# A change to a kernel

A Trainium2 kernel in raw Bass. Each change is traced through the code before it is run; then its result is given, and at the end why.

## The inputs

From the reference program:

~~~python
D_MODEL = 1024
BATCH = 1
SEQ = 512
DEPTH = 1
DEC_BATCH = 8
DEC_SEQ = 4
PAST_LEN = 2048
PAGE_SIZE = 128
D_MIX = D_MODEL
NSA_WIDTH = D_MIX // 2
GM_WIDTH = D_MIX - NSA_WIDTH
HEAD_DIM = 64
N_HEADS = NSA_WIDTH // HEAD_DIM
N_KV = 2
HPG = N_HEADS // N_KV
KV_WIDTH = N_KV * HEAD_DIM
L_BLK = 64
N_SEL = 16
WINDOW = 512
WIN_QBLK = 128
SEL_QBLK = 16
CMP_HIDDEN = 2 * HEAD_DIM
GM_DIM = 64
GM_GROUPS = GM_WIDTH // GM_DIM
CHUNK = 128
N_EGROUPS = 4
EXPERTS_PER_GROUP = 4
N_EXPERTS = N_EGROUPS * EXPERTS_PER_GROUP
TOP_K = 2
EXPERT_HIDDEN = 512
N_PROJ = NSA_WIDTH + 6 * KV_WIDTH + 3 * N_HEADS + 2 * GM_WIDTH
EPS = 1e-6
NEG_INF = -1e30
kernel_name = 'hymba_gmlp_nsa_hmoe_step'
~~~

The reference program's inputs, by name, type and shape:

~~~text
x_prompt: float32 [1, 512, 1024]
x_sample: float32 [8, 4, 1024]
cache_cmp_kv: float32 [1, 160, 128, 2, 2, 64]
cache_sel_kv: float32 [1, 160, 128, 2, 2, 64]
state_win_kv: float32 [1, 8, 512, 2, 2, 64]
page_table: int32 [8, 16]
norm1_g: float32 [1, 1024]
w_in: float32 [1, 1024, 2328]
pe_cmp: float32 [1, 2, 64, 64]
w_cmp1: float32 [1, 2, 4096, 128]
w_cmp2: float32 [1, 2, 128, 64]
gm_ln_g: float32 [1, 8, 64]
gm_ln_b: float32 [1, 8, 64]
w_spatial: float32 [1, 8, 128, 128]
b_spatial: float32 [1, 8, 128]
out_norm_g: float32 [1, 1024]
w_out: float32 [1, 1024, 1024]
norm2_g: float32 [1, 1024]
w_router_group: float32 [1, 1024, 4]
b_router_group: float32 [1, 4]
w_router_expert: float32 [1, 1024, 16]
b_router_expert: float32 [1, 16]
w_gate_e: float32 [1, 16, 1024, 512]
w_up_e: float32 [1, 16, 1024, 512]
w_down_e: float32 [1, 16, 512, 1024]
final_norm_g: float32 [1024]
~~~

## The kernel

This version passes the check below. Parts that the changes do not touch are left out, as marked.

~~~python
from contextlib import ExitStack
import numpy as np
import concourse.bass as bass
from concourse import mybir
F32 = mybir.dt.float32
I32 = mybir.dt.int32
U32 = mybir.dt.uint32
ALU = mybir.AluOpType
ACT = mybir.ActivationFunctionType
AX = mybir.AxisListType.X
P = 128
D = 1024
KD = D // P
SEQ = 512
NB, NT = 8, 4
NS = NB * NT
TOK = SEQ + NS
PT = SEQ // P
TILES = PT + 1
ROWS = [P] * PT + [NS]
H, HD, G, HPG = 8, 64, 2, 4
PAST, PAGE, L = 2048, 128, 64
PAGES = PAST // PAGE
BLKS = PAST // L
# ... lines 25 to 32 left out
WIN_SLOT = (4, 5, 4, 5, 4)
WIN_AT = (0, 0, 0, 0, 1024)
SEL_SLOT = (2, 3, 5, 4)
NPROJ = 2328
E, EH = 16, 512
FE = EH // P
CAP = 128
PASSES = -(-TOK // CAP)
# ... lines 41 to 46 stand in the diff
SELW = PAST + CURW
WINW = WIN + CURW
C_ID, C_ONE, C_TRI, C_HS = 0, 128, 256, 384
C_SG = 512
C_SO = C_SG + 256
# ... lines 52 to 54 left out
C_PM = C_PB + PT * 64
C_SB = C_PM + PT * 64
C_VM = C_SB + BLKS
C_WS = C_VM + H
C_IE = C_WS + NS
C_VT = C_IE + E
C_OF = C_VT + TILES
# ... lines 62 to 64 left out
C_ND = C_WB + WIN
def slopes():
    return np.exp2(-np.arange(1, H + 1, dtype=np.float64))
def constants():
# ... lines 69 to 72 left out
    c[:, C_TRI:C_TRI + P] = p[:, None] <= p[None, :]
# ... lines 74 to 78 left out
    for hf in range(2):
        token = (hf * HALF + b) * NT + t
        for r in range(P):
            c[token[r], C_SG + hf * P + r] = 1
            c[r, C_SO + (hf * H + head[r]) * NS + token[r]] = 1
# ... lines 84 to 86 left out
    for i in range(PT):
        for hh in range(H):
            at = i * 64 + hh * PBLK
            dist = (i * P + p)[:, None] - ((np.arange(PBLK) + 1) * L - 1)[None, :]
            c[:, C_PB + at:C_PB + at + PBLK] = np.where(dist >= 0, slopes()[hh] * dist, BIG)
# ... lines 92 to 95 left out
    q = np.arange(NS)
    c[:NS, C_WS:C_WS + NS] = (q[:, None] // NT == q // NT) & (q[:, None] <= q)
    c[:, C_IE:C_IE + E] = np.arange(E)
    for i in range(TILES):
        c[:ROWS[i], C_VT + i] = 1
# ... lines 101 to 104 left out
    c[:, C_CU:C_CU + NS] = np.where(mine & (back >= 0), slope[:, None] * back, BIG)
    dist = now[:, None] - (PAST - WIN + np.arange(WIN))
    c[:, C_WB:C_WB + WIN] = np.where(dist <= WIN, slope[:, None] * dist, BIG)
    j = np.arange(SEQ)
    back = p[:, None] - (j[None, :] - (SEQ - P))
    alibi = np.stack([np.where(back >= 0, s * back, BIG) for s in slopes()], 1).astype(np.float32)
    i = np.arange(BLKS)
    earlier = (i[None, :] < i[:, None]).astype(np.float32).reshape(1, -1)
    return c, alibi, np.repeat(earlier, P, 0)
def hybrid_layer(nc, t, o):
# ... lines 115 to 121 stand in the diff
        sems = {}
        def sem(name):
            if name not in sems:
                sems[name] = ctx.enter_context(nc.semaphore(name))
            return sems[name]
# ... lines 127 to 134 left out
        tabs = sb("tabs", [P, 4096])
        work = sb("work", [P, 3072])
        cst = sb("cst", [P, C_ND])
        gates = sb("gates", [P, TILES, 24])
        qbd = sb("qbd", [P, NB, 32])
        kcs = sb("kcs", [P, NB * BLKS])
# ... lines 141 to 143 left out
        pe = sb("pe", [P, 2, 32])
        peb = sb("peb", [P, 2])
        vec = sb("vec", [P, 2 * KD])
        pages = sb("pages", [1, P], I32)
        small = sb("small", [P, 160])
# ... lines 149 to 156 stand in the diff
        pb = [ctx.enter_context(nc.psum_tensor(f"pb{i}", [P, 512], F32)) for i in range(8)]
        ident = cst[:, C_ID:C_ID + P]
        ones = cst[:, C_ONE:C_ONE + P]
        xT = xr[:, 0:KD * TOK].rearrange("p (k n) -> p k n", k=KD)
        sq = [(ugr, vnr)[k // 4][:, (k % 4) * TOK:(k % 4 + 1) * TOK] for k in range(KD)]
# ... lines 162 to 164 left out
        rb = work[0:1, 2048:2048 + TOK]
        rtok = rt[:, 352:352 + TILES]
        rsq = rt[:, 357:357 + TILES]
        pacc = work[:, 0:256].rearrange("p (c n) -> p c n", c=2)
        w1 = ring[:, 0:2, :].rearrange("p s (l h) -> p s l h", h=P)
        hc = work[:, 0:1024].rearrange("p (c n) -> p c n", c=2)
        xp = ring[:, 4, 0:1024].rearrange("p (i c l n) -> p c i l n", i=PT, c=2, l=32)
        stg = work[:, 2048:3072].rearrange("p (s n) -> p s n", s=2)
        stk = work[:, 2048:3072].rearrange("p (s n) -> p s n", s=4)
        hp = small[:, 0:32].rearrange("p (c n) -> p c n", c=2)
        hrep = small[:, 32:96]
        lng = tabs[:, 0:512]
        lnb = tabs[:, 512:1024]
        wst = tabs[:, 1024:2048].rearrange("p (g n) -> p g n", g=GM)
        lsq = tabs[:, 2048:2560]
        wss = tabs[0:NS, 2560:2816].rearrange("p (g n) -> p g n", g=GM)
        bst = tabs[:, 2816:2824]
        bss = tabs[0:NS, 2824:2832]
        lst = tabs[:, 2832:2872]
# ... lines 184 to 186 left out
        ptwin = work[:, 0:512].rearrange("p (c n) -> p c n", c=4)
        ptcs = work[0:32, 512:640]
        ptcw = work[0:32, 640:768]
        ptc = [work[32 * (hf + 1):32 * (hf + 2), 768:896] for hf in range(2)]
        rank = work[:, 1024:2048].rearrange("p (a b) -> p a b", a=BLKS)
        earlier = work[:, 2048:3072]
        sb3 = [work[:, 512 * k:512 * (k + 1)] for k in range(3)]
        pts = [work[:, 1536 + 512 * k:2048 + 512 * k] for k in range(2)]
        alibi = tabs[:, :].rearrange("p (h n) -> p h n", h=H)
        pcT = rt[0:64, 0:128]
        oT = work[:, 2560:3072]
        mixT = [work[:, 1024 * k:1024 * (k + 1)].rearrange("p (c n) -> p c n", c=KD) for k in range(2)]
        x2 = xr[:, :].rearrange("p (i n) -> p i n", i=TILES)
        g2 = tabs[:, 0:1024]
        h2 = [tabs[:, 1024 * (1 + k):1024 * (2 + k)] for k in range(2)]
        h2T = tabs[:, 3072:4096].rearrange("p (c n) -> p c n", c=KD)
        wr = work[:, 2048:2208].rearrange("p (c n) -> p c n", c=KD)
        br = work[:, 2208:2228]
        xe = [ugr[:, 1024 * k:1024 * (k + 1)] for k in range(2)]
        xeT = [vnr[:, 1024 * k:1024 * (k + 1)].rearrange("p (c n) -> p c n", c=KD) for k in range(2)]
        kvf = kvn[:, :, :].rearrange("p i n -> p (i n)")
        ye = [kvf[:, 1024 * k:1024 * (k + 1)] for k in range(2)]
# ... lines 209 to 214 left out
        def after(eng, name, value):
            if not isinstance(value, int) or value > 0:
                eng.wait_ge(sem(name), value)
        def expert_units(b, first, eng, last):
            def unit(e, half, par):
                return e, b * E + e, par, b * (E // 2) + half
            first(*unit(0, 0, 0))
            first(*unit(1, 0, 1))
            last(*unit(0, 0, 0))
            first(*unit(2, 1, 0))
            last(*unit(1, 0, 1))
            with eng.Fori(1, E // 2 - 1) as m:
                first(*unit(2 * m + 1, m, 1))
                last(*unit(2 * m, m, 0))
                first(*unit(2 * m + 2, m + 1, 0))
                last(*unit(2 * m + 1, m, 1))
            first(*unit(E - 1, E // 2 - 1, 1))
# ... lines 232 to 235 left out
        def load_pages(eng, first, count, table, dst, name, at_once):
            def turn(j):
                for k in range(at_once):
                    page = eng.value_load(pages[0:1, bass.ds(j + first + k, 1)], min_val=0, max_val=NPOOL - 1)
                    eng.dma_start(dst[:, bass.ds(j * 256 + k * 256, 256)],
                                  table[bass.ds(page, 1), :, :].rearrange("o p n -> (o p) n")
# ... lines 242 to 248 left out
        units = [(i, br_, hh) for i in range(PT) for br_ in range(2) for hh in range(H)]
        CHUNKS = [range(0, 32), range(32, 64)]
        def compressed_at(*lags):
            at = {}
            for i in range(PT):
                for stage, lag in enumerate(lags):
# ... lines 255 to 260 left out
        def _(sp):
            def load(dst, src, name):
                sp.dma_start(dst, src).then_inc(sem(name), 16)
            def w_in(nb):
                a, b = CUT[nb]
                dst = ring[:, WIN_SLOT[nb], WIN_AT[nb]:WIN_AT[nb] + KD * (b - a)].rearrange("p (k n) -> p k n", k=KD)
                load(dst, t["w_in"][:, a:b].rearrange("(k p) n -> p k n", p=P), "win_in%d" % (nb % 2))
            cmp_dst = ring[:, 2:4, :].rearrange("p s n -> p (s n)")
            load(xr[:, 0:KD * TOK], t["xT"], "x_in")
            load(cst[:, :], t["consts"], "cst_in")
# ... lines 271 to 277 left out
            sp.wait_ge(sem("pages_in"), 16)
            load_pages(sp, 0, PAGES, t["cmp_pages"], cmp_dst, "cmp_in_sp", 4)
            w_in(BLK_U)
            load(lng, t["ln_g"].to_broadcast([P, 512]), "gm_in")
            load(lnb, t["ln_b"].to_broadcast([P, 512]), "gm_in")
            load(tabs[:, 1024:2048], t["ws_t"], "gm_in")
            load(tabs[0:NS, 2560:2816], t["ws_s"], "gm_in")
            load(bst, t["bs_t"], "gm_in")
            load(bss, t["bs_s"], "gm_in")
            for s in range(1, 4):
                sp.wait_ge(sem("proj_done"), TILES * s)
                w_in(s + 1)
                sp.wait_ge(sem("cmp_mm"), 2 * s)
                first = 32 * s
                load_pages(sp, first, PAGES, t["cmp_pages"], cmp_dst, "cmp_in_sp", 4)
                if s == 3:
                    rest = 2 * PAGES - PAGES - LATE
                    load_pages(sp, first + 2 * PAGES - rest, rest, t["cmp_pages"],
                               cmp_dst[:, (2 * PAGES - rest) * 256:], "cmp_in_sp", rest)
            def selected(hf):
                for q in range(0, HALF, 2):
                    if hf == 0:
                        if q == 0:
                            sp.wait_ge(sem("cmp_mm"), 8)
                        else:
                            sp.wait_ge(sem("proj_done"), TILES * 4)
                    elif q == 0:
                        sp.wait_ge(sem("samp_pv"), 1)
                    load_pages(sp, PAGES * (hf * HALF + q), PAGES, t["sel_pages"], ring[:, SEL_SLOT[q], :],
                               "sel_in%d" % q, 4)
                    if q == 0:
# ... lines 309 to 315 stand in the diff
            load(earlier, t["earlier"], "earlier_in")
            sp.wait_ge(sem("gm_done"), 1)
            load(tabs[:, :], t["alibi"], "alibi_in")
            selected(1)
            sp.wait_ge(sem("earlier_free"), 2)
            load(earlier, t["earlier"], "earlier_in")
            sp.wait_ge(sem("samp_pv"), 2)
            load(ring[:, 0:2, :].rearrange("p s n -> p (s n)").rearrange("p (k n) -> p k n", k=KD),
                 t["w_out"].rearrange("(k p) n -> p k n", p=P), "wout_in")
            for i in range(TILES):
                load(x2[0:ROWS[i], i, :], t["x"][i * P:i * P + ROWS[i], :], "xnat_in")
            sp.wait_ge(sem("attn_done"), 1)
            load(wr, t["w_router"], "router_in")
            load(br, t["b_router"].to_broadcast([P, 20]), "router_in")
            load(g2, t["g2"].to_broadcast([P, D]), "router_in")
            def slab(name, e):
                if isinstance(e, int):
                    return t[name][e]
                return t[name][bass.ds(e, 1), :, :].rearrange("o p n -> (o p) n")
            def gate(e, n, par, turn):
                after(sp, "g_mm", n - 1)
                load(ring[:, WG[par], :], slab("w_gate", e), "wg_in%d" % par)
            def up(e, n, par, turn):
                after(sp, "u_mm", n - 1)
                load(ring[:, WU[par], :], slab("w_up", e), "wu_in%d" % par)
            def gate_up(e, n, par, turn):
                gate(e, n, par, turn)
                up(e, n, par, turn)
            def down(e, n, par, turn):
                after(sp, "y_mm", 2 * n - 2)
                load(ring[:, WD[par], :], slab("w_down", e), "wd_in%d" % par)
# ... lines 347 to 349 left out
            sp.wait_ge(sem("out_mm"), 2 * TILES)
# ... lines 351 to 353 left out
            with sp.Fori(1, E // 2 - 1) as m:
# ... lines 355 to 361 left out
            sp.wait_ge(sem("flag_ready"), 1)
            more = sp.value_load(ints[0:1, 80:81], min_val=0, max_val=1)
            with sp.If(more != 0):
                with sp.Fori(1, PASSES) as b:
                    expert_units(b, gate_up, sp, down)
            sp.wait_ge(sem("y_all"), 1)
            load(gf, t["gf"].to_broadcast([P, D]), "gf_in")
            for i in range(TILES):
                sp.wait_ge(sem("out_ready"), i + 1)
                dst = o[0][i * P:(i + 1) * P, :] if i < PT else o[1]
                sp.dma_start(dst, yg[2 * i][0:ROWS[i], :]).then_inc(sem("stored"), 16)
            sp.wait_ge(sem("stored"), 16 * TILES)
        @block.tensor
        def _(te):
            def mm(out, lhsT, rhs, start=True, stop=True):
                return nc.tensor.matmul(out, lhsT, rhs, start=start, stop=stop)
            te.wait_ge(sem("cst_in"), 16)
            for k in range(KD):
                te.wait_ge(sem("sq_ready"), k + 1)
                for n in range(2):
                    ins = mm(pb[4 + n][:, 0:272], ones, sq[k][:, 272 * n:272 * (n + 1)], k == 0, k == KD - 1)
            ins.then_inc(sem("ss_mm"), 1)
            def position_bias():
                te.wait_ge(sem("pacc_ready"), 1)
                for c in range(2):
                    ins = mm(pb[7][:, c:c + 1], pacc[:, c, :], ones[:, 0:1])
                ins.then_inc(sem("peb_mm"), 1)
                te.wait_ge(sem("peb_ready"), 1)
            def compress(s):
# ... lines 391 to 396 left out
                if last:
                    te.wait_ge(sem("turn_out"), 2 * TILES)
                    count += PT
# ... lines 400 to 489 left out
            def sampled(hf):
# ... lines 491 to 513 left out
                mm(pb[7][:, 32:64], cst[:, C_HS:C_HS + P], small[:, 96:128]).then_inc(sem("imp_mm"), 1)
# ... lines 515 to 550 left out
            def prompt_compressed(i, stage):
# ... lines 552 to 563 left out
                else:
                    te.wait_ge(sem("pct_out"), i + 1)
                    mm(pb[4][:, :], pcT, vcp[:, :]).then_inc(sem("pcv_mm"), 1)
            def scores(u):
# ... lines 568 to 573 left out
                mm(pb[u % 2][:, 0:n], qT[r, h, i * P:i * P + P], kt[r, 0:n]).then_inc(sem("score_mm"), 1)
# ... lines 575 to 582 left out
            def values(u):
# ... lines 584 to 593 left out
                col = 128 + 256 * b + 64 * (hh // HPG)
# ... lines 595 to 625 left out
            for hh in range(H):
                for hf in range(2):
                    at = C_SO + (hf * H + hh) * NS
                    ins = mm(pb[0][0:NS, 64 * hh:64 * hh + 64], cst[:, at:at + NS], osm[:, hf, :], hf == 0, hf == 1)
            ins.then_inc(sem("osamp_mm"), 1)
            def mix_turn(i):
# ... lines 632 to 634 left out
                rows = ROWS[i]
# ... lines 636 to 641 left out
            def out_product(i):
                te.wait_ge(sem("mixT_ready"), 8 * (i + 1))
                te.wait_ge(sem("wout_in"), 16)
                for n in range(2):
# ... lines 646 to 648 left out
                    for k in range(KD):
                        ins = mm(pb[4 + j % 3][0:ROWS[i], :], mixT[i % 2][:, k, 0:ROWS[i]],
                                 wo[:, k, W * n:W * n + W], k == 0, k == KD - 1)
                    ins.then_inc(sem("out_mm"), 1)
            def turn_normed(i):
                rows = ROWS[i]
# ... lines 655 to 661 left out
            def router(i):
                rows = ROWS[i]
# ... lines 664 to 666 left out
                for k in range(KD):
                    ins = mm(pb[7][0:rows, 0:20], h2T[:, k, 0:rows], wr[:, k, :], k == 0, k == KD - 1)
# ... lines 669 to 676 left out
                    out_product(i - 1)
                if 2 <= i < TILES + 2:
                    turn_normed(i - 2)
            te.wait_ge(sem("x2_ready"), 2 * TILES)
# ... lines 681 to 693 stand in the diff
                for k in range(KD):
                    ins = nc.tensor.transpose(pb[k // 4][:, P * (k % 4):P * (k % 4) + CAP],
                                              xe[par][0:CAP, P * k:P * k + P], ident[0:CAP, 0:CAP])
                ins.then_inc(sem("xt_mm"), 1)
                te.wait_ge(sem("xt_ready"), 2 * n + 2)
                after(te, "h_ready", n)
                for slots, bank, weights, done in ((WG, 2, "wg_in", "g_mm"), (WU, 3, "wu_in", "u_mm")):
                    te.wait_ge(sem(weights + "%d" % par), 16 * (turn + 1))
                    wv = ring[:, slots[par], :].rearrange("p (k f) -> p k f", k=KD)
                    for f in range(FE):
                        for k in range(KD):
                            ins = mm(pb[bank][:, CAP * f:CAP * f + CAP], wv[:, k, P * f:P * f + P],
                                     xeT[par][:, k, 0:CAP], k == 0, k == KD - 1)
                    ins.then_inc(sem(done), 1)
            def down(e, n, par, turn):
                te.wait_ge(sem("h_ready"), n + 1)
                te.wait_ge(sem("wd_in%d" % par), 16 * (turn + 1))
                after(te, "y_out", 2 * n)
                wv = ring[:, WD[par], :].rearrange("p (f n) -> p f n", f=FE)
                for c in range(2):
                    for f in range(FE):
                        ins = mm(pb[4 + c][0:CAP, :], he[par][:, f, 0:CAP], wv[:, f, W * c:W * c + W], f == 0, f == FE - 1)
                    ins.then_inc(sem("y_mm"), 1)
            expert_units(0, gate_up, te, down)
# ... lines 718 to 723 stand in the diff
        def _(act):
            A = nc.scalar.activation
            act.wait_ge(sem("x_in"), 16)
            for k in range(KD):
# ... lines 728 to 744 left out
            def projected(n):
                nb, i = divmod(n, TILES)
                rows = ROWS[i]
# ... lines 748 to 786 left out
            for i in range(TILES):
                A(ov[0:ROWS[i], i, :], ug[0:ROWS[i], i, :], ACT.Square,
                  accum_out=rt[0:ROWS[i], 362 + i:363 + i]).then_inc(sem("mix_sq"), 1)
            block_of(BLK_KC)
            compress(3)
            for c in range(2):
                A(hp[:, c, :].rearrange("p (g i b) -> p i g b", g=G, i=PT),
                  pb[6 + c][:, 128:144].rearrange("p (i g b) -> p i g b", g=G, i=PT), ACT.Gelu_apprx_tanh,
# ... lines 795 to 800 left out
            for n in range(2):
                ins = nc.scalar.copy(kvn[32 + 32 * n:64 + 32 * n, PT, :], pb[7][32 * n:32 * n + 32, :])
# ... lines 803 to 824 left out
            def exponentials(u):
# ... lines 826 to 830 left out
                A(sb3[u % 3][:, 0:n], sb3[u % 3][:, 0:n], ACT.Exp, scale=-1.0, bias=rt[:, 128 + u % 4:129 + u % 4],
                  accum_out=rt[:, 136 + 8 * (u // H % 2) + hh:137 + 8 * (u // H % 2) + hh]).then_inc(sem("probs"), 1)
# ... lines 833 to 849 left out
            act.wait_ge(sem("attn_done"), 1)
            for i in range(TILES):
                if i == PT:
                    act.wait_ge(sem("osamp_mm"), 1)
                    nc.scalar.copy(ov[0:NS, PT, :], pb[0][0:NS, :]).then_inc(sem("osamp_out"), 1)
                    act.wait_ge(sem("osamp_out"), 1)
                act.wait_ge(sem("mix_sq"), TILES + i)
                A(work[0:ROWS[i], 2560:3072], ov[0:ROWS[i], i, :], ACT.Square,
                  accum_out=rt[0:ROWS[i], 367 + i:368 + i]).then_inc(sem("mix_sq"), 1)
            act.wait_ge(sem("recip"), 3)
            A(rt[:, 362:372], rt[:, 362:372], ACT.Sqrt).then_inc(sem("rstd"), 1)
# ... lines 861 to 867 left out
            def norm_of(i):
                for n in range(2):
                    act.wait_ge(sem("x2_ready"), 2 * i + n + 1)
                    after(act, "x2_sq", 2 * i + n)
                    A(work[0:ROWS[i], 2560:3072], x2[0:ROWS[i], i, W * n:W * n + W], ACT.Square,
                      accum_out=small[0:ROWS[i], 16 + 2 * i + n:17 + 2 * i + n]).then_inc(sem("x2_sq"), 1)
                act.wait_ge(sem("recip"), 4 + i)
                A(small[:, 48 + i:49 + i], small[:, 48 + i:49 + i], ACT.Sqrt).then_inc(sem("rstd"), 1)
            def rows_turned(i):
                act.wait_ge(sem("h2_turned"), i + 1)
                after(act, "logit_mm", i)
                nc.scalar.copy(h2T[:, 0:4, 0:ROWS[i]],
                               pb[2][:, :].rearrange("p (k n) -> p k n", k=4)[:, :, 0:ROWS[i]]).then_inc(sem("h2T_ready"), 1)
# ... lines 881 to 887 left out
            act.wait_ge(sem("rt_shifted"), 1)
            A(rt[:, 220:240], rt[:, 220:240], ACT.Exp).then_inc(sem("rt_exp"), 1)
            act.wait_ge(sem("rt_shifted"), 2)
            A(rt[:, 260:265], rt[:, 260:265], ACT.Exp).then_inc(sem("rt_exp"), 1)
            def turn_silu(e, n, par, turn):
                act.wait_ge(sem("xt_mm"), n + 1)
# ... lines 894 to 898 left out
                A(sg[par][:, :, 0:CAP], pb[2][:, 0:FE * CAP].rearrange("p (f n) -> p f n", f=FE), ACT.Silu).then_inc(sem("silu"), 1)
            def y_out(e, n, par, turn):
                act.wait_ge(sem("y_mm"), 2 * n + 1)
                after(act, "y_stored%d" % par, 16 * turn)
                nc.scalar.copy(ye[par][0:CAP, 0:512], pb[4][0:CAP, :]).then_inc(sem("y_out"), 1)
# ... lines 904 to 909 left out
            for i in range(TILES + 1):
                if i < TILES:
                    act.wait_ge(sem("x3_ready"), i + 1)
                    A(yg[2 * i + 1][0:ROWS[i], :], x2[0:ROWS[i], i, :], ACT.Square,
                      accum_out=small[0:ROWS[i], 32 + i:33 + i]).then_inc(sem("x3_sq"), 1)
# ... lines 915 to 918 left out
        def _(dve):
            V = nc.vector
            chain = [0]
            def link(ins):
                chain[0] += 1
                ins.then_inc(sem("dve_step"), 1)
                dve.wait_ge(sem("dve_step"), chain[0])
# ... lines 926 to 941 left out
            dve.sem_inc(sem("rs_ready"), 1)
# ... lines 943 to 952 left out
            dve.sem_inc(sem("pacc_ready"), 1)
            def turned(t):
# ... lines 955 to 973 left out
                if t == TILES - 1:
# ... lines 975 to 981 left out
                    dve.sem_inc(sem("qbd_ready"), 1)
# ... lines 983 to 1010 left out
            dve.sem_inc(sem("vn_ready"), 1)
# ... lines 1012 to 1024 left out
            dve.sem_inc(sem("gm_done"), 1)
# ... lines 1026 to 1034 left out
            V.tensor_copy(kcs[:, :], pb[6][:, 0:256]).then_inc(sem("comp_ready"), 1)
# ... lines 1036 to 1046 left out
            dve.sem_inc(sem("gate_ready"), 1)
            dve.sem_inc(sem("earlier_free"), 1)
# ... lines 1049 to 1055 left out
            def sampled(hf):
# ... lines 1057 to 1063 left out
                ttr(pc, pb[5][:, 0:32], cst[:, C_SB:C_SB + BLKS], mc).then_inc(sem("samp_biased"), 1)
# ... lines 1065 to 1129 left out
            def compressed(i, stage):
# ... lines 1131 to 1133 left out
                if stage == 0:
                    dve.wait_ge(sem("pcs_mm"), i + 1)
                    for g in range(G):
                        at = C_PB + 64 * i + 32 * g
                        ins = V.tensor_tensor(x[:, 32 * g:32 * g + 32], (pb[4], pb[7])[g][:, 32 * g:32 * g + 32],
                                              cst[:, at:at + 32], ALU.add)
                    link(ins)
                    link(V.tensor_reduce(mx, x3, AX, ALU.min))
                    V.tensor_tensor(x3, x3, mx[:, :, None].to_broadcast([P, H, PBLK]), ALU.subtract
                                    ).then_inc(sem("pcx_ready"), 1)
                elif stage == 1:
                    dve.wait_ge(sem("pce_ready"), i + 1)
                    link(V.tensor_reduce(sm, x3, AX, ALU.add))
                    link(V.reciprocal(sm, sm))
                    link(V.tensor_tensor(sm, sm, gates[:, i, 0:8], ALU.mult))
                    link(V.tensor_tensor(x, x, cst[:, C_PM + 64 * i:C_PM + 64 * i + 64], ALU.mult))
                    V.tensor_tensor(x3, x3, sm[:, :, None].to_broadcast([P, H, PBLK]), ALU.mult
                                    ).then_inc(sem("pcp_ready"), 1)
                else:
# ... lines 1153 to 1155 left out
                    V.tensor_copy(rt[0:64, 0:128], pb[7][0:64, 0:128]).then_inc(sem("pct_out"), 1)
            def combine(pair):
# ... lines 1158 to 1162 left out
                ri = rt[:, 152:160]
                link(V.reciprocal(ri, rt[:, at:at + 8]))
# ... lines 1165 to 1187 left out
            dve.sem_inc(sem("earlier_free"), 1)
# ... lines 1189 to 1191 left out
            dve.sem_inc(sem("attn_done"), 1)
            dve.wait_ge(sem("mix_sq"), 2 * TILES)
            rs = rt[:, 362:372]
# ... lines 1195 to 1197 left out
            for i in range(TILES):
                rows = ROWS[i]
                for m in range(2):
                    v = (ov, ug)[m][0:rows, i, :]
                    ins = V.tensor_scalar(v, v, rt[0:rows, 367 - 5 * m + i:368 - 5 * m + i], None, ALU.mult)
                    if m == 0:
                        link(ins)
                ins.then_inc(sem("mix_ready"), 1)
            dve.wait_ge(sem("xnat_in"), 16 * TILES)
# ... lines 1207 to 1212 stand in the diff
                    dve.wait_ge(sem("out_mm"), 2 * i + n + 1)
                    v = x2[0:rows, i, W * n:W * n + W]
                    V.tensor_tensor(v, pb[4 + (2 * i + n) % 3][0:rows, :], v, ALU.add).then_inc(sem("x2_ready"), 1)
                dve.wait_ge(sem("x2_sq"), 2 * i + 2)
# ... lines 1217 to 1227 left out
            def routed(i):
                rows = ROWS[i]
                dve.wait_ge(sem("h2_turned"), i + 1)
                after(dve, "logit_mm", i)
# ... lines 1232 to 1234 left out
                V.tensor_tensor(lg[0:rows, i, :], pb[7][0:rows, 0:20], br[0:rows, :], ALU.add
# ... lines 1236 to 1241 left out
            dve.wait_ge(sem("logit_out"), TILES)
            def b3(x, n):
                return x[:, :, None].to_broadcast([P, TILES, n])
            def col(a):
# ... lines 1246 to 1324 stand in the diff
            dve.wait_ge(sem("flag_ready"), 1)
            def turn_mult(e, n, par, turn):
                dve.wait_ge(sem("xt_mm"), n + 1)
                after(dve, "u_mm", n - 1)
                V.tensor_copy(xeT[par][:, 4:8, 0:CAP], pb[1][:, :].rearrange("p (k n) -> p k n", k=4)[:, :, 0:CAP]
# ... lines 1330 to 1332 left out
                after(dve, "y_mm", 2 * n - 2)
                V.tensor_tensor(he[par][:, :, 0:CAP], sg[par][:, :, 0:CAP], pb[3][:, 0:FE * CAP].rearrange("p (f n) -> p f n", f=FE), ALU.mult
                                ).then_inc(sem("h_ready"), 1)
            def y_out(e, n, par, turn):
                dve.wait_ge(sem("y_mm"), 2 * n + 2)
                after(dve, "y_stored%d" % par, 16 * turn)
                V.tensor_copy(ye[par][0:CAP, 512:1024], pb[5][0:CAP, :]).then_inc(sem("y_out"), 1)
# ... lines 1340 to 1345 stand in the diff
            def combined_rows(i):
                rows = ROWS[i]
                dve.wait_ge(sem("yg_in%d" % i), 32)
                for k in range(2):
# ... lines 1350 to 1360 left out
            def last_norm(i):
                rows = ROWS[i]
# ... lines 1363 to 1370 left out
                    mean_square(i - 1)
                    last_norm(i - 1)
        @block.gpsimd
        def _(po):
# ... lines 1375 to 1383 stand in the diff
                after(po, "cmp_mm", 2 * s)
                load_pages(po, 32 * s + PAGES, PAGES, t["cmp_pages"], cmp_dst[:, PAGES * 256:], "cmp_in_po", 4)
            po.wait_ge(sem("vn_ready"), 1)
            po.dma_start(o[8], vn[0:NS, PT, :]).then_inc(sem("gmv_out"), 16)
            po.wait_ge(sem("cmp_mm"), 6)
            for i in range(TILES):
                rows = ROWS[i]
                first = PAGES + 3 * i
                load_pages(po, 96 + first, 3, t["cmp_pages"], cmp_dst[:, first * 256:], "cmp_in_po", 3)
                po.wait_ge(sem("proj_out"), BLK_KC * TILES + i + 1)
                dst = o[2][i * P:i * P + P] if i < PT else o[3]
                po.dma_start(dst, stk[0:rows, i % 4, :]).then_inc(sem("kvc_first" if i == 0 else "kvc_out"), 16)
# ... lines 1396 to 1399 left out
            for i in range(TILES):
                rows = ROWS[i]
                dst = o[4][i * P:i * P + P] if i < PT else o[5]
                po.dma_start(dst, kvn[0:rows, i, 0:256]).then_inc(sem("kv_out"), 16)
                po.wait_ge(sem("proj_out"), BLK_KW * TILES + i + 1)
                dst = o[6][i * P:i * P + P] if i < PT else o[7]
                po.dma_start(dst, kvn[0:rows, i, 256:512]).then_inc(sem("kv_out"), 16)
# ... lines 1407 to 1439 stand in the diff
                    nc.gpsimd.tensor_copy(ints[0:CAP, 82 + par:83 + par], slot_tokens[0:CAP, bass.ds(b * E + e, 1)])
                    po.drain()
                    po.indirect_dma_start(xe[par][0:CAP, :], None, scratch_h2,
                                          bass.IndirectOffsetOnAxis(ints[0:CAP, 82 + par:83 + par].bitcast(U32), 0),
# ... lines 1444 to 1453 stand in the diff
                gather(2, 0)
                y_store(0, 0)
                with po.Fori(1, E // 2 - 1) as m:
                    gather(2 * m + 1, 1)
                    y_store(2 * m - 1, 1)
                    gather(2 * m + 2, 0)
                    y_store(2 * m, 0)
                gather(E - 1, 1)
                for e in range(E - 3, E):
                    y_store(e, e % 2)
            def results(table, column, name):
                last_row = po.to_reg(table.shape[0] - 1)
                for i in range(TILES):
                    for k in range(2):
                        at = column + 5 * k + i
                        po.indirect_dma_start(
                            yg[2 * i + k][0:ROWS[i], :], None, table,
# ... lines 1471 to 1485 stand in the diff
                    po.wait_ge(sem("y_stored%d" % k), 16 * E // 2 * PASSES)
                results(scratch_z, 84, "more_in")
                po.wait_ge(sem("more_in"), 32 * TILES)
            po.sem_inc(sem("y_all"), 1)
            results(scratch_y, 10, "yg_in")
# ... lines 1491 to 1494 left out
def _layouts(inp):
    def a(name):
        return np.asarray(inp[name])
    x = np.concatenate([a("x_prompt")[0], a("x_sample").reshape(NS, D)], 0)
# ... lines 1499 to 1504 left out
    return {
# ... lines 1506 to 1518 left out
        "ws_s": np.tile(ws[:, :NT, :NT].transpose(2, 0, 1), (NB, 1, NB)).reshape(NS, GM * NS),
# ... lines 1520 to 1529 left out
_OUTS = [(SEQ, D), (NS, D)] + [(SEQ, 256), (NS, 256)] * 3 + [(NS, 512)]
_SHAPES = [(1, SEQ, D), (NB, NT, D)] + [(1, 1, SEQ, 2, G, HD), (1, NB, NT, 2, G, HD)] * 3 + [(1, NB, NT, GM, HD)]
def kernel(**inputs):
# ... lines 1533 to 1538 left out
    for name, a in _layouts(inputs).items():
        a = _np.ascontiguousarray(a)
        arrays[f"in_{name}_dram"] = a
        aps[name] = nc.dram_tensor(f"in_{name}_dram", a.shape, _mybir.dt.from_np(a.dtype), kind="ExternalInput").ap()
    outs = [nc.dram_tensor(f"out_{i}_dram", s, F32, kind="ExternalOutput").ap() for i, s in enumerate(_OUTS)]
    hybrid_layer(nc, aps, outs)
    r = _run(nc, [arrays], core_ids=[0])
    return tuple(r.results[0][f"out_{i}_dram"].reshape(s) for i, s in enumerate(_SHAPES))
~~~

## The check

Each version is built for the chip and then run in the instruction-level simulator with its race detector on. The run must end, and the outputs must be finite and agree with the reference within bounds. A version can fail by a data race, a semaphore race, a deadlock, NaN or inf, wrong values, a read of memory that it has not written, or a refusal by the build. The simulator fills memory that was never written with NaN and refuses most reads of bytes that still belong to an earlier tile.

## Change 1, to the kernel above

~~~diff
--- before.py
+++ after.py
@@ -41,6 +41,7 @@
 EPS = 1e-6
 BIG = 1e30
 FAR = 1 << 20
+NONE = 1024
 HALF = NB // 2
 SLOT = 4096
 CURW = NS
@@ -115,7 +116,6 @@
     scratch_h2 = nc.dram_tensor("h2_rows", (TOK, D), F32, kind="Internal").ap()
     scratch_y = nc.dram_tensor("expert_rows", (E * CAP, D), F32, kind="Internal").ap()
     scratch_z = nc.dram_tensor("more_expert_rows", (E * (PASSES - 1) * CAP, D), F32, kind="Internal").ap()
-    scratch_ix = nc.dram_tensor("slot_tokens", (PASSES * CAP * E, 1), I32, kind="Internal").ap()
     with ExitStack() as ctx:
         def sb(name, shape, dt=F32):
             return ctx.enter_context(nc.sbuf_tensor(name, shape, dt))
@@ -149,8 +149,11 @@
         osm = sb("osm", [P, 2, HD])
         rt = sb("rt", [P, 512])
         ints = sb("ints", [P, 96], I32)
-        empty = tabs[:, 3584:3584 + PASSES * CAP * E // P].bitcast(I32)
         slot_tokens = qbd[:, :, :].rearrange("p b n -> p (b n)")[:, 0:PASSES * E].bitcast(I32)
+        slot_row = kcs[:, 0:CAP]
+        slot_row_i = kcs[:, P:P + CAP].bitcast(I32)
+        in_slot = work[:, 0:2 * TILES * P].rearrange("p (i k n) -> p i k n", i=TILES, k=2)
+        token_of = work[:, 1280:1440].rearrange("p (k i e) -> p k i e", k=2, i=TILES)
         def vcs(b):
             r = 32 + 32 * (b // HALF)
             return kvn[r:r + 32, PT, P * (b % HALF):P * (b % HALF) + P]
@@ -309,7 +312,6 @@
                         load(ring[:, hf, :].rearrange("p (q n) -> p q n", q=HALF),
                              t["win"][hf * HALF:(hf + 1) * HALF].rearrange("q p n -> p q n"), "wst_in%d" % hf)
             selected(0)
-            sp.wait_ge(sem("slots_empty"), 16)
             sp.wait_ge(sem("earlier_free"), 1)
             sp.wait_ge(sem("kvc_first"), 16)
             sp.wait_ge(sem("kvc_out"), 16 * (TILES - 1))
@@ -681,13 +683,22 @@
             te.wait_ge(sem("logit_out"), TILES)
             te.wait_ge(sem("onehot_ready"), 1)
             oh = rt[:, 0:TILES * E].rearrange("p (i e) -> p i e", e=E)
-            for i in range(TILES):
-                for j in range(i):
-                    mm(pb[6][:, E * i:E * i + E], ones, oh[:, j, :], j == 0, False)
-                mm(pb[6][:, E * i:E * i + E], cst[:, C_TRI:C_TRI + P], oh[:, i, :], i == 0, True)
-            for j in range(TILES):
-                ins = mm(pb[7][:, 0:E], ones, oh[:, j, :], j == 0, j == TILES - 1)
+            mm(pb[6][:, 0:TILES * E], cst[:, C_TRI:C_TRI + P], oh[:, :, :], True, False)
+            for j in range(PT):
+                ins = mm(pb[6][:, E * (j + 1):TILES * E], ones, oh[:, j:j + 1, :].to_broadcast([P, PT - j, E]),
+                         False, j == PT - 1)
             ins.then_inc(sem("pos_mm"), 1)
+            for j in range(PT):
+                mm(pb[7][:, 0:E], ones, oh[:, j, :], j == 0, False)
+            mm(pb[7][:, 0:E], ones[0:NS, :], oh[0:NS, PT, :], False, True).then_inc(sem("pos_mm"), 1)
+            def slot_table(b):
+                for i in range(TILES):
+                    te.wait_ge(sem("in_slot"), TILES * b + i + 1)
+                    for k in range(2):
+                        ins = mm(pb[6][0:CAP, 128:128 + E], in_slot[0:ROWS[i], i, k, 0:CAP], token_of[0:ROWS[i], k, i, :],
+                                 i == 0 and k == 0, i == PT and k == 1)
+                ins.then_inc(sem("slot_mm"), 1)
+            slot_table(0)
             def gate_up(e, n, par, turn):
                 te.wait_ge(sem("xe_in%d" % par), 16 * (turn + 1))
                 after(te, "xt_ready", 2 * n)
@@ -718,6 +729,8 @@
             te.wait_ge(sem("flag_ready"), 1)
             more = te.value_load(ints[0:1, 80:81], min_val=0, max_val=1)
             with te.If(more != 0):
+                for b in range(1, PASSES):
+                    slot_table(b)
                 with te.Fori(1, PASSES) as b:
                     expert_units(b, gate_up, te, down)
         @block.scalar
@@ -1207,6 +1220,11 @@
             dve.wait_ge(sem("router_in"), 48)
             lg = rt[:, 80:180].rearrange("p (i n) -> p i n", i=TILES)
             link(V.memset(rt[:, 80:180], 0.0))
+            token = rt[:, 500:500 + TILES]
+            dve.wait_ge(sem("iota"), 2)
+            V.tensor_copy(slot_row, slot_row_i)
+            link(V.tensor_copy(token, ints[:, 20:25]))
+            link(V.tensor_scalar(token, token, -float(NONE), None, ALU.add))
             def residual(i):
                 rows = ROWS[i]
                 for n in range(2):
@@ -1246,79 +1264,80 @@
                 return rt[:, a:a + TILES]
             def mat(a, n):
                 return rt[:, a:a + TILES * n].rearrange("p (i n) -> p i n", n=n)
+            def both(x):
+                return x.rearrange("p (k i e) -> p k i e", k=2, i=TILES)
             i4 = cst[:, C_IE:C_IE + 4][:, None, :].to_broadcast([P, TILES, 4])
             i16 = cst[:, C_IE:C_IE + E][:, None, :].to_broadcast([P, TILES, E])
-            def first_of(x, top, idx, tmp):
-                link(V.tensor_tensor(tmp, x, b3(top, 4), ALU.not_equal))
-                link(V.tensor_scalar(tmp, tmp, 16.0, None, ALU.mult))
-                link(V.tensor_tensor(tmp, tmp, i4, ALU.add))
-                link(V.tensor_reduce(idx, tmp, AX, ALU.min))
+            gmax, ex2 = col(180), col(260)
+            first, tmp4, ge, ohg = col(185), mat(190, 4), mat(220, 4), mat(240, 4)
+            top1, top2, w1c, w2c = col(285), col(290), col(305), col(310)
+            ex = rt[:, 315:325]
+            ohs = rt[:, 330:490]
+            pos = rt[:, 490:500]
+            oh = mat(0, E)
+            le = work[:, 1600:1680].rearrange("p (i e) -> p i e", e=E)
+            tmp16 = work[:, 1680:1760].rearrange("p (i e) -> p i e", e=E)
+            prod = work[:, 1760:1920]
+            off, tf = work[:, 1920:1930], work[:, 1930:1940]
+            def first_of(x, top, index, tmp, dst):
+                n = tmp.shape[2]
+                link(V.tensor_tensor(tmp, x, b3(top, n), ALU.not_equal))
+                link(V.scalar_tensor_tensor(out=tmp, in0=tmp, scalar=64.0, in1=index, op0=ALU.mult, op1=ALU.add))
+                link(V.tensor_reduce(first, tmp, AX, ALU.min))
+                link(V.tensor_tensor(dst, tmp, b3(first, n), ALU.is_equal))
             lgg = lg[:, :, 0:4]
-            gmax, grp, tmp4 = col(180), col(185), mat(190, 4)
             link(V.tensor_reduce(gmax, lgg, AX, ALU.max))
-            first_of(lgg, gmax, grp, tmp4)
-            ge = mat(220, 4)
+            first_of(lgg, gmax, i4, tmp4, ohg)
+            link(V.tensor_scalar(ohg, ohg, -1.0, BIG, ALU.add, ALU.mult))
+            link(V.tensor_tensor(le.rearrange("p i (g e) -> p i g e", g=4), lg[:, :, 4:20].rearrange("p i (g e) -> p i g e", g=4),
+                                 ohg[:, :, :, None].to_broadcast([P, TILES, 4, 4]), ALU.add))
+            link(V.tensor_reduce(top1, le, AX, ALU.max))
+            first_of(le, top1, i16, tmp16, both(ohs)[:, 0])
+            link(V.scalar_tensor_tensor(out=le, in0=both(ohs)[:, 0], scalar=-2 * BIG, in1=le, op0=ALU.mult, op1=ALU.add))
+            link(V.tensor_reduce(top2, le, AX, ALU.max))
+            first_of(le, top2, i16, tmp16, both(ohs)[:, 1])
+            V.tensor_tensor(oh, both(ohs)[:, 0], both(ohs)[:, 1], ALU.add).then_inc(sem("onehot_ready"), 1)
+            link(V.tensor_tensor(token_of, both(ohs), token[:, None, :, None].to_broadcast([P, 2, TILES, E]), ALU.mult))
             V.tensor_tensor(ge, lgg, b3(gmax, 4), ALU.subtract).then_inc(sem("rt_shifted"), 1)
-            oh4, le = mat(240, 4), mat(265, 4)
-            link(V.tensor_tensor(oh4, i4, b3(grp, 4), ALU.is_equal))
-            link(V.memset(rt[:, 265:285], 0.0))
-            for g in range(4):
-                link(V.tensor_tensor(tmp4, lg[:, :, 4 + 4 * g:8 + 4 * g], oh4[:, :, g:g + 1].to_broadcast([P, TILES, 4]),
-                                     ALU.mult))
-                link(V.tensor_tensor(le, le, tmp4, ALU.add))
-            top1, top2, id1, id2, w1c, w2c = (col(285 + 5 * k) for k in range(6))
-            link(V.tensor_reduce(top1, le, AX, ALU.max))
-            first_of(le, top1, id1, tmp4)
-            link(V.tensor_tensor(tmp4, i4, b3(id1, 4), ALU.is_equal))
-            link(V.tensor_scalar(tmp4, tmp4, -BIG, None, ALU.mult))
-            link(V.tensor_tensor(le, le, tmp4, ALU.add))
-            link(V.tensor_reduce(top2, le, AX, ALU.max))
-            first_of(le, top2, id2, tmp4)
-            V.tensor_tensor(rt[:, 260:265], top2, top1, ALU.subtract).then_inc(sem("rt_shifted"), 1)
-            e1, e2 = col(315), col(320)
-            for idx, ex in ((id1, e1), (id2, e2)):
-                link(V.scalar_tensor_tensor(out=ex, in0=grp, scalar=4.0, in1=idx, op0=ALU.mult, op1=ALU.add))
-            oh = mat(0, E)
-            ohs = [mat(330, E), mat(410, E)]
-            valid = cst[:, C_VT:C_VT + TILES]
-            for ex, dst in ((e1, ohs[0]), (e2, ohs[1])):
-                link(V.tensor_tensor(dst, i16, b3(ex, E), ALU.is_equal))
-                link(V.tensor_tensor(dst, dst, b3(valid, E), ALU.mult))
-            V.tensor_tensor(oh, ohs[0], ohs[1], ALU.add).then_inc(sem("onehot_ready"), 1)
-            dve.wait_ge(sem("rt_exp"), 1)
+            V.tensor_tensor(ex2, top2, top1, ALU.subtract).then_inc(sem("rt_shifted"), 1)
+            def slot_table(b):
+                for i in range(TILES):
+                    rows = ROWS[i]
+                    V.tensor_tensor(in_slot[0:rows, i, :, 0:CAP], slot_row[0:rows, None, :].to_broadcast([rows, 2, CAP]),
+                                    pos.rearrange("p (k i) -> p k i", k=2)[0:rows, :, i, None].to_broadcast([rows, 2, CAP]),
+                                    ALU.is_equal).then_inc(sem("in_slot"), 1)
+                dve.wait_ge(sem("slot_mm"), b + 1)
+                V.tensor_scalar(slot_tokens[0:CAP, E * b:E * b + E], pb[6][0:CAP, 128:128 + E], float(NONE), None, ALU.add
+                                ).then_inc(sem("slots_ready"), 1)
+            dve.wait_ge(sem("pos_mm"), 1)
+            link(V.tensor_tensor(both(prod), both(ohs),
+                                 pb[6][:, 0:TILES * E].rearrange("p (i e) -> p i e", e=E)[:, None, :, :].to_broadcast(
+                                     [P, 2, TILES, E]), ALU.mult))
+            link(V.tensor_reduce(pos, prod.rearrange("p (i e) -> p i e", e=E), AX, ALU.add))
+            slot_table(0)
+            dve.wait_ge(sem("rt_exp"), 2)
             link(V.tensor_reduce(gmax, ge, AX, ALU.add))
             link(V.reciprocal(gmax, gmax))
-            dve.wait_ge(sem("rt_exp"), 2)
-            ex2 = col(260)
             link(V.tensor_scalar(w1c, ex2, 1.0, None, ALU.add))
             link(V.reciprocal(w1c, w1c))
             link(V.tensor_tensor(w1c, w1c, gmax, ALU.mult))
             link(V.tensor_tensor(w2c, w1c, ex2, ALU.mult))
-            dve.wait_ge(sem("pos_mm"), 1)
-            cum = mat(80, E)
-            link(V.tensor_copy(cum, pb[6][:, 0:TILES * E].rearrange("p (i e) -> p i e", e=E)))
-            poss, tf, off = (col(490), col(495)), col(500), col(505)
-            for k, ex in enumerate((e1, e2)):
-                pos = poss[k]
-                link(V.tensor_tensor(ohs[k], ohs[k], cum, ALU.mult))
-                link(V.tensor_reduce(pos, ohs[k], AX, ALU.add))
-                link(V.tensor_scalar(pos, pos, -1.0, None, ALU.add))
-                link(V.scalar_tensor_tensor(out=tf, in0=pos, scalar=float(E), in1=ex, op0=ALU.mult, op1=ALU.add))
-                link(V.tensor_copy(ints[:, 5 * k:5 * k + 5], tf))
-                dve.sem_inc(sem("slots_ready"), 1)
-            for k, ex in enumerate((e1, e2)):
-                pos = poss[k]
-                link(V.tensor_scalar(off, pos, CAP - 0.5, float(FAR), ALU.is_gt, ALU.mult))
-                link(V.tensor_tensor(off, off, pos, ALU.add))
-                link(V.scalar_tensor_tensor(out=tf, in0=ex, scalar=float(CAP), in1=off, op0=ALU.mult, op1=ALU.add))
-                link(V.tensor_copy(ints[:, 10 + 5 * k:15 + 5 * k], tf))
-                link(V.tensor_scalar(off, pos, CAP - 0.5, float(FAR), ALU.is_lt, ALU.mult))
-                link(V.tensor_tensor(off, off, pos, ALU.add))
-                link(V.tensor_scalar(off, off, -float(CAP), None, ALU.add))
-                link(V.scalar_tensor_tensor(out=tf, in0=ex, scalar=float((PASSES - 1) * CAP), in1=off, op0=ALU.mult,
-                                            op1=ALU.add))
-                link(V.tensor_copy(ints[:, 84 + 5 * k:89 + 5 * k], tf))
+            link(V.tensor_tensor(both(prod), both(ohs), cst[:, C_IE:C_IE + E][:, None, None, :].to_broadcast([P, 2, TILES, E]),
+                                 ALU.mult))
+            link(V.tensor_reduce(ex, prod.rearrange("p (i e) -> p i e", e=E), AX, ALU.add))
+            link(V.tensor_scalar(off, pos, CAP + 0.5, float(FAR), ALU.is_gt, ALU.mult))
+            link(V.tensor_tensor(off, off, pos, ALU.add))
+            link(V.tensor_scalar(off, off, -1.0, None, ALU.add))
+            link(V.scalar_tensor_tensor(out=tf, in0=ex, scalar=float(CAP), in1=off, op0=ALU.mult, op1=ALU.add))
+            link(V.tensor_copy(ints[:, 10:20], tf))
+            link(V.tensor_scalar(off, pos, CAP + 0.5, float(FAR), ALU.is_lt, ALU.mult))
+            link(V.tensor_tensor(off, off, pos, ALU.add))
+            link(V.tensor_scalar(off, off, -float(CAP + 1), None, ALU.add))
+            link(V.scalar_tensor_tensor(out=tf, in0=ex, scalar=float((PASSES - 1) * CAP), in1=off, op0=ALU.mult,
+                                        op1=ALU.add))
+            link(V.tensor_copy(ints[:, 84:94], tf))
             top = rt[:, 511:512]
+            dve.wait_ge(sem("pos_mm"), 2)
             link(V.tensor_reduce(top, pb[7][:, 0:E], AX, ALU.max))
             link(V.tensor_scalar(top, top, CAP + 0.5, None, ALU.is_gt))
             V.tensor_copy(ints[:, 80:81], top).then_inc(sem("flag_ready"), 1)
@@ -1340,6 +1359,10 @@
             expert_units(0, turn_mult, dve, y_out)
             more = dve.value_load(ints[0:1, 80:81], min_val=0, max_val=1)
             with dve.If(more != 0):
+                for b in range(1, PASSES):
+                    V.tensor_scalar(pos, pos, -float(CAP), None, ALU.add).then_inc(sem("next_slots"), 1)
+                    dve.wait_ge(sem("next_slots"), b)
+                    slot_table(b)
                 with dve.Fori(1, PASSES) as b:
                     expert_units(b, turn_mult, dve, y_out)
             wcs = (w1c, w2c)
@@ -1375,9 +1398,6 @@
             def store(dst, src, name, n=16):
                 po.dma_start(dst, src).then_inc(sem(name), 16)
             nc.gpsimd.iota(ints[:, 20:25], pattern=[[P, TILES]], base=0, channel_multiplier=1).then_inc(sem("iota"), 1)
-            nc.gpsimd.memset(empty[:, :], FAR).then_inc(sem("iota"), 1)
-            po.wait_ge(sem("iota"), 2)
-            store(scratch_ix.rearrange("(p n) o -> p (n o)", p=P), empty[:, :], "slots_empty")
             cmp_dst = ring[:, 2:4, :].rearrange("p s n -> p (s n)")
             po.wait_ge(sem("pages_in"), 16)
             for s in range(3):
@@ -1407,33 +1427,29 @@
             po.wait_ge(sem("samp_pv"), 1)
             for q in (1, 3):
                 load_pages(po, PAGES * (HALF + q), PAGES, t["sel_pages"], ring[:, SEL_SLOT[q], :], "sel_in%d" % q, 4)
+            po.wait_ge(sem("attn_done"), 1)
+            nc.gpsimd.iota(slot_row_i, pattern=[[1, CAP]], base=1, channel_multiplier=0).then_inc(sem("iota"), 1)
             for i in range(TILES):
                 rows = ROWS[i]
                 po.wait_ge(sem("h2_ready"), i + 1)
                 po.dma_start(scratch_h2[i * P:i * P + rows, :], h2[i % 2][0:rows, :]).then_inc(sem("h2_out%d" % (i % 2)), 16)
             po.wait_ge(sem("mix_used"), TILES)
-            po.wait_ge(sem("attn_done"), 1)
             for k in range(2):
                 nc.gpsimd.memset(xe[k], 0.0).then_inc(sem("xe_zero"), 1)
-            po.wait_ge(sem("slots_empty"), 16)
-            for k in range(2):
-                po.wait_ge(sem("slots_ready"), k + 1)
-                for i in range(TILES):
-                    rows = ROWS[i]
-                    po.indirect_dma_start(
-                        scratch_ix, bass.IndirectOffsetOnAxis(ints[0:rows, 5 * k + i:5 * k + i + 1].bitcast(U32), 0),
-                        ints[0:rows, 20 + i:21 + i], None).then_inc(sem("slots_out"), 16)
-            po.wait_ge(sem("slots_out"), 16 * 2 * TILES)
-            def slots_back(b):
-                po.dma_start(slot_tokens[0:CAP, E * b:E * b + E],
-                             scratch_ix[b * CAP * E:(b + 1) * CAP * E, :].rearrange("(s e) o -> s (e o)", e=E)
-                             ).then_inc(sem("slots_back"), 16)
-            slots_back(0)
             for k in range(2):
                 po.wait_ge(sem("h2_out%d" % k), 16 * (3 - k))
-            po.wait_ge(sem("slots_back"), 16)
             po.wait_ge(sem("xe_zero"), 2)
+            po.wait_ge(sem("slots_ready"), 1)
             last_token = po.to_reg(TOK - 1)
+            def gathered(e):
+                par = e % 2
+                after(po, "xt_mm", e - 1)
+                po.indirect_dma_start(xe[par][0:CAP, :], None, scratch_h2,
+                                      bass.IndirectOffsetOnAxis(slot_tokens[0:CAP, e:e + 1].bitcast(U32), 0),
+                                      bounds_check=last_token, oob_is_err=False).then_inc(sem("xe_in%d" % par), 16)
+            def stored(e):
+                po.wait_ge(sem("y_out"), 2 * e + 2)
+                po.dma_start(scratch_y[e * CAP:(e + 1) * CAP, :], ye[e % 2][0:CAP, :]).then_inc(sem("y_stored%d" % (e % 2)), 16)
             def passes(b):
                 def gather(e, par):
                     after(po, "xt_mm", b * E + e - 1)
@@ -1444,10 +1460,7 @@
                                           bounds_check=last_token, oob_is_err=False).then_inc(sem("xe_in%d" % par), 16)
                 def y_store(e, par):
                     po.wait_ge(sem("y_out"), 2 * (b * E + e) + 2)
-                    if isinstance(b, int):
-                        dst = scratch_y[bass.ds(e * CAP, CAP), :]
-                    else:
-                        dst = scratch_z[bass.ds((e * (PASSES - 1) + b - 1) * CAP, CAP), :]
+                    dst = scratch_z[bass.ds((e * (PASSES - 1) + b - 1) * CAP, CAP), :]
                     po.dma_start(dst, ye[par][0:CAP, :]).then_inc(sem("y_stored%d" % par), 16)
                 gather(0, 0)
                 gather(1, 1)
@@ -1471,15 +1484,19 @@
                             bass.IndirectOffsetOnAxis(ints[0:ROWS[i], at:at + 1].bitcast(U32), 0),
                             bounds_check=last_row, oob_is_err=False
                         ).then_inc(sem(name if name == "more_in" else name + str(i)), 16)
-            passes(0)
+            gathered(0)
+            gathered(1)
+            for e in range(2, E):
+                gathered(e)
+                stored(e - 2)
+            stored(E - 2)
+            stored(E - 1)
             for k in range(2):
                 po.wait_ge(sem("y_stored%d" % k), 16 * E // 2)
             po.wait_ge(sem("flag_ready"), 1)
             more = po.value_load(ints[0:1, 80:81], min_val=0, max_val=1)
             with po.If(more != 0):
-                for b in range(1, PASSES):
-                    slots_back(b)
-                po.wait_ge(sem("slots_back"), 16 * PASSES)
+                po.wait_ge(sem("slots_ready"), PASSES)
                 with po.Fori(1, PASSES) as b:
                     passes(b)
                 for k in range(2):
~~~

### Trace

1. The diff, in order.
- Adds `NONE = 1024`. Drops DRAM `scratch_ix` and the `empty` view of tabs.
- New views: `slot_row` kcs 0:128, `slot_row_i` kcs 128:256, `in_slot` work 0:1280, `token_of` work 1280:1440.
- SP drops its `slots_empty` wait.
- TensorE: prefix counts in pb[6] 0:80 with broadcast operands, totals in pb[7], `pos_mm` now counts 2. `slot_table` writes pb[6] 128:144 and increments `slot_mm`; it also runs inside the If.
- VectorE: `token` in rt 500:505, routing rewritten, temporaries in work 1600:1940, new semaphores `in_slot` and `next_slots`.
- Pool: early memset and store go, a second iota appears, scatters and read-back go, pass 0 is unrolled with `gathered`/`stored`, and `passes` serves later passes only.

2. Does kcs hold live data when the second iota writes it? Pool first executes `po.wait_ge(sem("attn_done"), 1)`. kcs is copied from pb[6] for the compressed sampled scores, and VectorE posts `attn_done` after those sampled phases. The view ends at 128+128 = 256 = NB*BLKS, so it fits. VectorE reads after `iota` reaches 2; only the two iotas increment it, so 2 means both. `ints[:, 20:25]` is covered by the same wait.

3. Could that wait lock up? VectorE waits for iota before `residual`, and Pool waits for `attn_done`, which VectorE already posted. Between Pool's `samp_pv` wait and the iota stand only page loads. No printed line needs the later residual, so no cycle forms. `slot_row` is copied without a link, but two linked instructions follow it on VectorE's strict FIFO, and their waits come before its use.

4. Do the work regions collide? mixT occupies 0:2048. TensorE's last read of it ends with `out_mm`, which every `residual` waits for, and the routing starts after `logit_out` = 5. wr and br are at 2048:2228 and the square scratch at 2560:3072; the new temporaries end at 1940. Placement of `sg`, `he`, `yg` is in left-out lines; whether they share work cannot be decided.

5. Prefix counts. The first matmul starts 80 columns with TRI, so out[m] sums rows k <= m per tile. For j = 0 the addend covers columns 16:80, 64 wide, with rhs [128,4,16]; j = 3 covers 64:80, rhs [128,1,16]. Tile j is thus added to every later tile, and j stops at 3, so only full tiles are broadcast. Tile 4 rows 32..127 come from the zeroed `lg`, finite, and reach only m >= 32, which is unused. The start clears bits for the bank and sets them on all 80 columns, so later writes add. Columns 0:64 never see a stop flag; the Trainium skill states `last_mm` has no effect on the chip. Totals use `oh[0:NS, PT, :]`, so padding is not counted, replacing the old `valid` mask.

6. Bank conflicts: VectorE reads pb[6] after `pos_mm` 1 while TensorE may be writing pb[7], a different bank. TensorE writes pb[6] 128:144 only after the first `in_slot`, which follows the linked read of pb[6]. VectorE then reads after `slot_mm` 1. pb[7] is read after `pos_mm` 2. Experts use banks 0 to 5. Earlier out products in pb[4..6] were consumed before `x2_ready` 10.

7. Routing values. `first_of` gives 64*(x != top)+index, so the minimum is the first maximum. `ohg` becomes 0 for the chosen group and -1e30 elsewhere; `le` is then logit or -1e30. The first choice gets -2e30, so the second comes from three remaining group members. Weights use sum of exp and top2-top1 as before. rt ranges: ohg 240:260, ex2 260:265, ge 220:240, ex 315:325, ohs 330:490, pos 490:500, token 500:505; none overlap. ACT's two exponentials touch 220:240 and 260:265 only, and VectorE waits `rt_exp` 2 before reading either.

8. Slot table. pos is 1-based; `slot_row` is 1..128. For token 300, `token_of` holds -724 at its expert; the sum plus 1024 gives 300. An empty slot gives 1024 > 543 and the bounds check skips it; xe rows there hold zeros or an earlier expert's finite rows. A position of 129 matches no slot in pass 0, and b = 1 subtracts 128. Operands are restricted to ROWS, so unwritten `in_slot` rows are never read. Integers up to 1024 are exact in fp32. The output is 128 rows by 16 int32 in slot_tokens, all indexed rows written.

9. Row indices. `off` = pos-1, plus FAR above 128.5; tf = ex*128+off. The (k i) order gives column 10+5k+i, as `results` uses. The second set is pos-129 plus ex*512, at 84:94 of 96.

10. Operand legality: the DVE products have at most three free dims and one PSUM input. Pool touches only SBUF. The gather index is a [128,1] view of qbd bitcast to U32, the same form as the ints index. 3-D moving operands against a 2-D output carry equal counts, 80 and 64.

11. Pool order in pass 0. gathered(0) and (1) need no `xt_mm`. gathered(2) needs 1; stored(0) needs `y_out` 2. TensorE runs first 0, first 1, last 0, first 2, so last 0 precedes its need for gather 2. gathered(3) needs 2, already met. stored(2) needs last 2, behind first 3, whose gather is issued earlier. The tail stores 14 and 15 follow gather 15. Each parity counts 8*16 = 128, matching the final wait. One DMA per parity semaphore is in flight: gather 2 follows `xt_mm` 1, which needed `xe_in0` 16.

12. Does a removed wait leave something bare? SP's `slots_empty` protected the early store out of tabs 3584 onward; that store is gone. xe's zeroing stays behind `mix_used` and the earlier `attn_done`. h2 rows wait on `h2_out` 48 and 32.

13. The If branch: TensorE and VectorE both loop b = 1..4 before their Fori. `next_slots` orders the pos update; in_slot is rewritten after `slot_mm` b; Pool waits `slots_ready` 5, the full total. This branch also relies on token_of surviving pass 0, which the left-out placements decide.

14. No printed line supports a failure. The riskiest new access is the slot-table write into pb[6] beside VectorE's count read, closed by the `in_slot` increment after the linked read. Residual doubt lies in the builder's view of the broadcast matmul and the unseen buffers. The forecast is a pass.

Verdict before the run: it passes the check (chance of passing: 79 in 100).

### Result

The version passed the check. It also gave the right result on a Trainium2 chip.

## Why change 1 passed

A near version deadlocked:

~~~text
DeadlockException: Deadlock detected!
simulate(): machine quiescent with 45 timeline(s) still parked — deadlock:
  core 0 I-1037: parked on SemWait { wait: SyncWait { sync_type: semaphore, id: 131, ant_name: Some("out_mm"), wait_mode: sem_ge_imm, wait_value: Some(10), wait_reg: None }, receive_overhead_ns: 0 }
  core 0 I-3040: parked on SemWait { wait: SyncWait { sync_type: semaphore, id: 198, ant_name: Some("x2_ready"), wait_mode: sem_ge_imm, wait_value: Some(1), wait_reg: None }, receive_overhead_ns: 29 }
[cut]
~~~

From that version to this one:

~~~diff
--- before.py
+++ after.py
@@ -1361,5 +1361,6 @@
             with dve.If(more != 0):
                 for b in range(1, PASSES):
-                    link(V.tensor_scalar(pos, pos, -float(CAP), None, ALU.add))
+                    V.tensor_scalar(pos, pos, -float(CAP), None, ALU.add).then_inc(sem("next_slots"), 1)
+                    dve.wait_ge(sem("next_slots"), b)
                     slot_table(b)
                 with dve.Fori(1, PASSES) as b:
@@ -1427,4 +1428,6 @@
             for q in (1, 3):
                 load_pages(po, PAGES * (HALF + q), PAGES, t["sel_pages"], ring[:, SEL_SLOT[q], :], "sel_in%d" % q, 4)
+            po.wait_ge(sem("attn_done"), 1)
+            nc.gpsimd.iota(slot_row_i, pattern=[[1, CAP]], base=1, channel_multiplier=0).then_inc(sem("iota"), 1)
             for i in range(TILES):
                 rows = ROWS[i]
@@ -1432,8 +1435,6 @@
                 po.dma_start(scratch_h2[i * P:i * P + rows, :], h2[i % 2][0:rows, :]).then_inc(sem("h2_out%d" % (i % 2)), 16)
             po.wait_ge(sem("mix_used"), TILES)
-            po.wait_ge(sem("attn_done"), 1)
             for k in range(2):
                 nc.gpsimd.memset(xe[k], 0.0).then_inc(sem("xe_zero"), 1)
-            nc.gpsimd.iota(slot_row_i, pattern=[[1, CAP]], base=1, channel_multiplier=0).then_inc(sem("iota"), 1)
             for k in range(2):
                 po.wait_ge(sem("h2_out%d" % k), 16 * (3 - k))
~~~

The place most easily broken is the position of the second Pool iota. VectorE now executes `dve.wait_ge(sem("iota"), 2)` before `residual` is reached, and `residual` supplies the `x2_ready` counts. Pool increments `iota` once at its start and a second time through `nc.gpsimd.iota(slot_row_i, ...)`.

In this version that iota follows `po.wait_ge(sem("attn_done"), 1)` and stands before the loop with `po.wait_ge(sem("h2_ready"), i + 1)`. VectorE posts `attn_done` before it waits on `iota`, so the second increment can arrive.

In the near version the iota stood after the `h2_ready` loop, the `mix_used` wait and the memsets. Pool therefore needed normalised rows of x2 first, and those need `residual`, which sat behind VectorE's wait: a cycle. The message fits. `x2_ready` was still short of 1, and a wait for `out_mm` at 10 was parked, which is likely SP's `sp.wait_ge(sem("out_mm"), 2 * TILES)`. The printed part of the message names neither the VectorE nor the Pool wait, so that pair is read from the code.

The rule comes from the code: each queue blocks at its own wait, so an increment must not stand behind a wait that depends on what its waiter does after waiting for it. Early placement also needs kcs to be dead, which the `attn_done` wait is there to secure.

The trace in hindsight. Step 3 decided it: it set VectorE's `iota` wait before `residual` and found only page loads and the already posted `attn_done` ahead of the Pool iota. That is exactly what the near version violated. Step 14 nevertheless ranked the pb[6] slot table as riskiest.

Step 10's "Pool touches only SBUF" is false as worded: Pool's DMAs read `scratch_h2` and write `scratch_y` in DRAM; its compute operands are in SBUF. The other counts hold on recount.

Steps 2, 4 and 13 rested partly on left-out lines. The result settles the doubt about the broadcast matmul operands, and shows no harmful overlap of buffers on the path taken. Whether the overflow branch under `more != 0` was taken is not printed.

To carry over. When a wait for another engine's increment is added ahead of a producer loop, list every wait that stands before that increment on its own queue and check that none depends on the loop.
